# A change to a kernel

A Trainium2 kernel in raw Bass. Each change is traced through the code before it is run; then its result is given, and at the end why.

## The inputs

From the reference program:

~~~python
D_MODEL = 1024
BATCH = 1
SEQ = 256
DEPTH = 2
MIX_WIDTH = D_MODEL
RWKV_WIDTH = MIX_WIDTH // 2
HEAD_SIZE = 64
RWKV_HEADS = RWKV_WIDTH // HEAD_SIZE
DECAY_LORA = 64
AAA_LORA = 64
MV_LORA = 32
GATE_LORA = 128
RWKV_COLS = 3 * RWKV_WIDTH + DECAY_LORA + AAA_LORA + GATE_LORA
POOL_WIDTH = MIX_WIDTH - RWKV_WIDTH
POOL_WINDOWS = (2, 4, 8, 16)
POOL_GROUP = POOL_WIDTH // len(POOL_WINDOWS)
IN_COLS = RWKV_COLS + POOL_WIDTH
GN_EPS = 64e-5
NORM_EPS = 1e-6
N_KEYS = 128
N_EXPERTS = N_KEYS * N_KEYS
PEER_HEADS = 8
PEER_QDIM = 256
PEER_HALF = PEER_QDIM // 2
PEER_TOPK = 16
TOK_BLOCK = 128
N_A_LAYERS = DEPTH // 2
N_B_LAYERS = DEPTH - N_A_LAYERS
D_RNN = D_MODEL
LRU_HEADS = 4
LRU_BLOCK = D_RNN // LRU_HEADS
CONV_WIDTH = 4
LRU_C = 8.0
MLA_HEADS = 16
QK_NOPE = 64
QK_ROPE = 32
V_HEAD = 64
Q_LORA = 384
KV_LORA = 256
ROPE_THETA = 10000.0
Q_BLOCK = 128
ATTN_SCALE = 1.0 / math.sqrt(QK_NOPE + QK_ROPE)
N_EXPERTS_2 = N_KEYS * N_KEYS
PEER_HALF_2 = PEER_QDIM // 2
def setup_inputs(seed=0):
    out = dict(first_inputs(seed))
    for name, value in second_inputs(seed + 1).items():
        if name != "x":
            out[name + "_2"] = value
    return out
def setup_inputs(seed=0):
    import zlib
    import numpy as np
    out = dict(_drawn_inputs(seed))
    spreads = {}
    factors = {'ln1_g': 4.77,
     'w_up': 5.05,
     'a0': 3.014,
     'a_up': 3.254,
     'vres_down': 5.455,
     'vres_mu': 6.845,
     'vres_v0': 5.183,
     'vres_up': 5.301,
     'k_k': 43.416,
     'k_a': 4.692,
     'r_k': 3.383,
     'lnx_g': 23.485,
     'lnx_b': 21.514,
     'pool_scale': 5.471,
     'ln2_g': 3.833,
     'lnf_g': 3.636,
     'norm_mix_g_2': 2.712,
     'norm_ffn_g_2': 3.09,
     'lru_ba_2': 8.0,
     'lru_bx_2': 5.598,
     'kv_ada_b_2': 5.929,
     'kv_norm_g_2': 8.0,
     'mla_kv_latent_g_2': 7.328,
     'mla_q_latent_g_2': 8.0,
     'final_g_2': 7.761}
    for name, (base, spread) in spreads.items():
        noise = np.random.default_rng([zlib.crc32(name.encode()), seed]).standard_normal(out[name].shape)
        drawn = base * np.exp(spread * noise) if base else spread * noise
        out[name] = __import__('jax').numpy.asarray(drawn.astype(out[name].dtype))
    for name, factor in factors.items():
        out[name] = (out[name] * factor).astype(out[name].dtype)
    return out
~~~

## The kernel

This version passes the check below. Parts that the changes do not touch are left out, as marked.

~~~python
from contextlib import ExitStack, contextmanager
import numpy as np
import concourse.bass as bass
from concourse import mybir
F32 = mybir.dt.float32
F32R = mybir.dt.float32r
U32 = mybir.dt.uint32
I32 = mybir.dt.int32
ALU = mybir.AluOpType
ACT = mybir.ActivationFunctionType
AX = mybir.AxisListType
P = 128
T = 256
D = 1024
DC = D // P
TT = T // P
# ... lines 17 to 20 left out
HEADS = 8
# ... lines 22 to 32 left out
RAW = 4
SPL = 2
# ... lines 35 to 58 left out
SEGS = {}
# ... lines 60 to 63 left out
def _plan():
    n = w = 0
    for l in range(4):
# ... lines 67 to 72 left out
        for name, count in mix + [(f"q{l}", 16)]:
            SEGS[name] = (n, count, "w", w)
            n, w = n + count, w + count
        SEGS[f"u{l}"] = (n, KEYS, "u", l)
# ... lines 77 to 80 left out
        SEGS[f"v{l}"] = (n, KEYS, "v", l)
# ... lines 82 to 84 left out
TAKEN = {}
_e = 0
for _name in SEGS:
    TAKEN[_name] = _e
    if _name[0] != "v":
        _e += SEGS[_name][1]
# ... lines 91 to 96 left out
FOLD_STEPS = (3, 5, 7, 9, 11, 13, 14, 15)
BELOW = 64
AT_TAIL, IN_NORM = 2, [0, 2, 2, 4]
FOLDS_BEFORE = [0, 0, 48, 96, 160]
# ... lines 101 to 106 stand in the diff
EB = 4
POOL_FROM, POOL_TO = 2, 4
GATE_BANKS = [4, 6]
GROUPS = T // 8
# ... lines 111 to 125 left out
def in_loops(eng, name, a, b, body):
    tiles_in_loops(eng, SEGS[name][0] + a, b - a, lambda n, j, k, i: body(n, j, k + a, i))
def tiles_in_loops(eng, first, count, body):
    k = 0
    while k < count and first + k < RAW:
# ... lines 131 to 141 left out
class Seen:
    def __init__(self, eng, chain):
        self.eng, self.chain_sem, self.base, self.here = eng, chain, {}, None
    def __call__(self, sem, k=1):
        if self.here is None:
            self.base[sem.name] = self.base.get(sem.name, 0) + k
            self.eng.wait_ge(sem, self.base[sem.name])
        else:
            i, per, got = self.here
            got[sem.name] = got.get(sem.name, 0) + k
            at = self.base.get(sem.name, 0) + got[sem.name]
            self.eng.wait_ge(sem, at if i is None else i * per[sem.name] + at)
    def skip(self, sem, k):
        if self.here is None:
# ... lines 156 to 158 left out
    def link(self, ins, sem=None):
        sem = sem or self.chain_sem
# ... lines 161 to 173 left out
def build(nc, x_in_dram, w_tiles, u_tiles, v_tiles, params, consts, lora, lru_w, mla_w, mla_uv, keys_t, pool_inv,
          positions, out):
    with ExitStack() as ctx:
        def sb(name, shape, dt=F32):
            return ctx.enter_context(nc.sbuf_tensor(name, shape, dt))
        def sem(name):
            return ctx.enter_context(nc.semaphore(name))
        arena = sb("arena", [P, KEYS * T])
        raw = sb("raw", [P, RAW, D])
# ... lines 183 to 190 stand in the diff
        mod_kv = sb("mod_kv", [P, 16])
        gain = sb("gain", [P, DC])
        c_act = sb("c_act", [P, 2, DC])
        acc = sb("acc", [P, D])
        v_first = sb("v_first", [P, G4, T])
        sel = sb("sel", [P, 3, T])
        minus_w = sb("minus_w", [P, T // 2])
        ps = ctx.enter_context(nc.psum_tensor("ps", [P, 8, 512], F32))
# ... lines 199 to 204 left out
        def carve(spec):
            at, got = 0, {}
            for name, shape in spec:
                size = int(np.prod(shape))
                v = arena[:, at:at + size]
# ... lines 210 to 213 left out
                at += size
            assert at <= KEYS * T, at
# ... lines 216 to 218 left out
        def act_slot(k, i):
            if i is None:
                return act_at[:, k // EB, :, k % EB, :]
            return act_at[:, bass.ds(i + k // EB, 1), :, k % EB, :].rearrange("p b q t -> p (b q) t")
# ... lines 223 to 225 left out
        def by_quads(v):
            return v.rearrange("p (q t) -> p q t", t=4)
# ... lines 228 to 250 left out
        ml = carve([("w", (DC, T)), ("ck", (2, T)), ("krz", (2, T)), ("cq", (3, T)), ("uq", (48, P)),
                    ("uk", (16, P)), ("uv", (2, D)), ("late", (4, D)), ("kn", (DC, T)), ("kr", (T,)), ("qn", (DC, T)),
                    ("qr", (4, T)), ("cos", (T,)), ("sin", (T,)), ("ang", (T,)), ("v", (TT, D)), ("mbias", (TT, T)),
                    ("s", (2, 2, TT, T)), ("pT", (2, TT, T)), ("posi", (T,)), ("posf", (T,)), ("posq", (TT,)),
                    ("posqi", (TT,)), ("st", (4, 8)), ("sq", (3, T)), ("rinv", (T,))])
# ... lines 256 to 263 left out
        TK_SLOT = (KEYS - -(-sum(int(np.prod(shape)) for _, shape in choice) // T)) // EB * EB
        SC_SLOT = TK_SLOT - TT * 16 * P // T
        assert SC_SLOT > STEPS + PAIRS + 2 and TK_SLOT > LATE > SC_SLOT + 2 and (LATE + 1) % EB == 0 and KEYS - LATE == GROUPS + 1
        tk = carve([("w", (DC, T)), ("keys", (16, P)), ("q", (16, T)), ("gap", (SC_SLOT * T - 8192,)),
                    ("sc", (TT, 16, P)), *choice])
        sum_sb = carve([("gap", (24 * D,)), ("sum", (TT, D))])["sum"]
        oh1 = sb("oh1", [P, 2, 4, P])
        by_row = sb("by_row", [P, 2 * TT])
        eps = sb("eps", [P, 2])
        root_of_row, rinv_of_row = by_row[:, 0:TT], by_row[:, TT:2 * TT]
        oh2 = sb("oh2", [P, 2, 4, P])
# ... lines 275 to 280 left out
        def late_acc(l, turn, i=None):
            a = FOLD_AT[l][turn]
            if a is None:
                return acc[:, :]
            return arena[:, a:a + D] if i is None else arena[:, bass.ds(i * D + a, D)]
# ... lines 286 to 297 left out
        wa_hi, wa_lo = h_hi, h_lo
# ... lines 299 to 302 left out
        def pooled_sums(g):
            return ps[:, POOL_BANK + g // 2, (g % 2) * T:(g % 2 + 1) * T]
        def pair_bank(bank):
            return ps[:, bank, :].rearrange("p (j g k) -> p j g k", j=2, g=G4)
# ... lines 307 to 312 stand in the diff
        x_in = sem("x_in")
        small_in = sem("small_in")
        c_ready = sem("c_ready")
        folded = sem("folded")
# ... lines 317 to 417 left out
        ranked = sem("ranked")
# ... lines 419 to 432 left out
        def _(sp):
# ... lines 434 to 436 left out
            for k in range(FIRST):
                if k >= RAW:
                    sp.wait_ge(folded, k - RAW + 1)
                sp.dma_start(raw[:, k % RAW, :], w_tiles[ADA[0][0] + k]).then_inc(loaded[k % RAW], 16)
            for name, (first, count, source, s0) in SEGS.items():
                def load(n, j, k, i, name=name, source=source, s0=s0):
                    if i is None and n < RAW:
                        sp.wait_ge(folded, FIRST - RAW + n + 1)
                    elif i is None and name == "out0" and n - RAW < SEGS[name][0]:
                        sp.wait_ge(late0_folded, n - SEGS[name][0] + 16 - RAW + 1)
                    else:
                        sp.wait_ge(lo_done, n - RAW + 1)
                    slot = j % RAW
# ... lines 450 to 455 left out
                    sp.dma_start(raw[:, slot, :], src).then_inc(loaded[slot], 16)
# ... lines 457 to 460 left out
                if name == "in0":
# ... lines 462 to 467 left out
                    for t in range(16):
                        if t < RAW:
                            sp.wait_ge(lo_done, count - RAW + t + 1)
                        else:
                            sp.wait_ge(late0_folded, t - RAW + 1)
                        slot = (count + t) % RAW
                        sp.dma_start(raw[:, slot, :], w_tiles[ADA[0][0] + 32 + t]).then_inc(loaded[slot], 16)
# ... lines 475 to 479 left out
                for k in range(min(RAW, count)):
                    load(first + k, first + k, k, None)
                if count > RAW:
                    in_loops(sp, name, RAW, count, load)
# ... lines 484 to 488 left out
        def _(pool):
            seen = Seen(pool, chains["pool"])
            def fetch_late(l):
                first, count = ADA[l]
                pool.wait_ge(gated, T // 8 * l)
                for t in range(count):
                    if t >= 2:
# ... lines 496 to 501 stand in the diff
                pool.memset(act_slot(LATE, None), 1.0)
                pool.memset(arena[:, (LATE + 1) * T:KEYS * T], 1.0).then_inc(ones_in, 1)
                for m in range(n):
                    if m >= 2:
# ... lines 506 to 511 left out
            def moving_averages(l):
                zp, inv = rk["zp"], rk["inv"]
                pool.wait_ge(taken, TAKEN[f"in{l}"] + SEGS[f"in{l}"][1])
# ... lines 515 to 530 left out
                for a, b in enumerate((pa, pb)):
                    ins = pool.tensor_tensor(b[:, a::2, :], b[:, a::2, :], zp[:, a::2, 16:], ALU.subtract)
# ... lines 533 to 535 left out
            for l in range(4):
# ... lines 537 to 553 left out
                else:
                    pool.dma_start(ml["posi"].bitcast(I32), positions[0:1, :].broadcast_to([P, T])).then_inc(pos_in, 16)
                    for tt in range(TT):
                        pool.dma_start(ml["posqi"][:, tt:tt + 1].bitcast(I32),
                                       positions[0:1, tt * P:(tt + 1) * P].rearrange("a p -> p a")).then_inc(pos_in, 16)
                    a = ml_at("uq")
                    pool.dma_start(arena[:, a:a + 64 * P].rearrange("p (m k) -> p m k", k=P), mla_w).then_inc(small_in, 16)
# ... lines 561 to 566 stand in the diff
        @block.scalar
        def _(act):
            seen = Seen(act, chains["act"])
            def upper(n, j, i, name):
                early = (FIRST if name == "in0" else FIRST + 16) // RAW
                turn = (j // RAW + 1 + early) if i is None else i + (j // RAW + 1 + early)
                act.wait_ge(loaded[j % RAW], turn * 16)
                if j >= SPL:
                    act.wait_ge(tile_used, n - SPL + 1)
                act.copy(t_hi[:, j % SPL, :], raw[:, j % RAW, :]).then_inc(hi_done, 1)
            def ahead(name):
                first = SEGS[name][0]
                upper(first, first, None, name)
                upper(first + 1, first + 1, None, name)
            def uppers_and_squares(name, then):
                first, count = SEGS[name][:2]
                for k in range(2, count):
                    upper(first + k, first + k, None, name)
                    if k >= 3:
                        act.wait_ge(taken, TAKEN[name] + k - 2)
                        square_of(k - 3)
                upper(first + count, first + count, None, then)
                for c in range(count - 3, count):
                    act.wait_ge(taken, TAKEN[name] + c + 1)
                    square_of(c)
            def project(name, take_out, then=None):
                first, count = SEGS[name][:2]
                def step(n, j, k, i):
                    upper(n, j, i, name)
                    take_out(k, j % 2).then_inc(taken, 1)
                tiles_in_loops(act, first + 2, count - 2, step)
                for k in (count - 2, count - 1):
                    act.wait_ge(tile_used, first + k + 1)
                    take_out(k, (first + k) % 2).then_inc(taken, 1)
                    if then:
                        upper(first + k + 2, first + k + 2, None, then)
            def at(k):
# ... lines 604 to 613 left out
            def modulate(shift):
                for c in range(DC):
                    seen(normed)
                    act.activation(h_hi[:, c, :], wide[:, c, :], ACT.Identity, bias=shift[:, c:c + 1]).then_inc(h_up, 1)
            def split_upper(ready):
                for c in range(DC):
                    seen(ready)
                    act.copy(h_hi[:, c, :], wide[:, c, :]).then_inc(h_up, 1)
            def rwkv(l):
                rw, name = rk["rw"], f"in{l}"
                first, count = SEGS[name][:2]
                got, s = TAKEN[name], 2 + l
                quarter = lambda bank, g: ps[:, bank + g // 2, (g % 2) * T:(g % 2 + 1) * T]
                k_k, k_a = pcol(f"k_k{l}"), pcol(f"k_a{l}")
                def beside(p):
                    if p + s == 1:
                        act.wait_ge(taken, got + 1)
                        act.activation(rw[0:64, 12, :], rw[0:64, 12, :], ACT.Tanh).then_inc(lora_in, 1)
                    if p + s == 2:
                        act.wait_ge(taken, got + 2)
                        act.activation(rw[:, 13, :], rw[:, 13, :], ACT.Sigmoid).then_inc(lora_in, 1)
                    if 1 <= p <= 4:
                        g = p - 1
                        act.wait_ge(taken, got + s + p)
# ... lines 638 to 672 left out
                    elif p == 10:
                        of = lambda b: b.rearrange("p g (c t) -> p (g c) t", t=CH)
                        act.wait_ge(decays, 3 * l + 2)
                        act.copy(of(rk["Pprev"])[:, :, 1:], of(rk["Pc"])[:, :, 0:CH - 1]).then_inc(decays, 1)
# ... lines 677 to 682 left out
                for k in range(count):
# ... lines 684 to 686 left out
                    act.wait_ge(tile_used, n + 1)
                    if 14 <= m < 18:
                        act.wait_ge(taken, got + k)
                        act.copy(rk["zp"][:, m - 14, 16:], ps[:, n % 2, 0:T]).then_inc(taken, 1)
# ... lines 691 to 697 left out
                act.copy(pairs(rk["bonus"]), ps[:, 2:4, :]).then_inc(bonus_out, 1)
# ... lines 699 to 724 left out
                for c in range(G4):
                    seen(mix_ready)
                    act.copy(h_hi[:, c, :], wide[:, c, :]).then_inc(h_up, 1)
            def chunks(l):
                def out_of(name, k):
                    act.wait_ge(pe_blk, l * PAIR_STEPS + NTH[name, k] + 1)
                    act.copy(pair_at[k][name], pair_bank(NTH[name, k] % 8)).then_inc(blk_copied, 1)
# ... lines 732 to 734 left out
            def lru():
# ... lines 736 to 766 left out
                for k in range(count):
# ... lines 768 to 770 left out
                    act.wait_ge(tile_used, n + 1)
                    to = lr["rp"][:, k, 3:] if k < 8 else lr["gate"][:, k - 8, :]
                    act.copy(to, ps[:, n % 2, 0:T]).then_inc(taken, 1)
# ... lines 774 to 799 left out
                act.wait_ge(taken, got + 16)
                for c in range(DC):
                    act.activation(lr["gate"][:, c, :], lr["gate"][:, c, :], ACT.Gelu).then_inc(gelu_out, 1)
                ahead("lout")
                split_upper(mix_ready)
            def attention():
                pairs = lambda v, j: v[:, 2 * j:2 * j + 2, :].rearrange("p a t -> p (a t)")
                def take(to, bank):
                    seen(kv_mm)
                    act.copy(to, ps[:, bank, :]).then_inc(kv_out, 1)
# ... lines 810 to 819 left out
                def turned(h):
                    seen(pt_mm)
                    act.copy(ml["pT"][:, h % 2].rearrange("p a t -> p (a t)"), ps[:, 4 + h % 2, :]).then_inc(pt_out, 1)
                def attended(j):
                    seen(av_mm)
                    act.copy(h_hi[:, j, :], ps[:, 6, 0:T]).then_inc(av_up, 1)
# ... lines 826 to 829 left out
                for k in range(3):
                    if k == 0:
                        upper(first + 2, first + 2, None, "dq")
                    act.wait_ge(tile_used, first + k + 1)
                    act.copy(ml["cq"][:, k, :], ps[:, (first + k) % 2, 0:T]).then_inc(taken, 1)
# ... lines 835 to 864 left out
            def modulate_for(which, then):
                first = SEGS[then][0]
# ... lines 867 to 891 left out
            def distances(l, m):
                act.wait_ge(sel_ready, TT * (l + 1))
# ... lines 894 to 906 left out
            def tiles_and_hots(l):
                name = f"u{l}"
                first = SEGS[name][0]
                below = SEGS[f"v{l}"][0]
                for k in range(LATE, KEYS):
# ... lines 912 to 916 left out
                    else:
                        act.wait_ge(tile_used, first + k + 1)
                    act.activation(ps[:, b, 0:T], ps[:, b, 0:T], ACT.Gelu).then_inc(act_up, 1)
                    if k - LATE + 1 < GROUPS:
                        distances(l, k - LATE + 1)
                        weights(l, k - LATE + 1)
            def peer(l):
                project(f"q{l}", lambda k, b: act.copy(tk["q"][:, at(k), :], ps[:, b:b + 1, 0:T]), f"u{l}")
                for tt in range(TT):
                    for b in range(4):
                        seen(score_mm)
                        act.copy(tk["sc"][:, tt, 4 * b:4 * b + 4, :].rearrange("p a k -> p (a k)"),
# ... lines 929 to 950 stand in the diff
                act.wait_ge(gated, GROUPS * (l + 1))
                def upper_gated(k, i, j):
                    act.copy(by_quads(wa_hi[:, j % 4, :]), act_slot(k, i)).then_inc(wah, 1)
                def step(n, j, k, i):
                    upper(n, j, i, name)
                    upper_gated(j - first + 1, i, j + 1)
                upper_gated(0, None, first)
                upper_gated(1, None, first + 1)
                tiles_in_loops(act, first + 1, KEYS - 2, step)
                upper(first + KEYS - 1, first + KEYS - 1, None, name)
                act.wait_ge(tile_used, first + KEYS)
                for tt in range(TT):
                    ins = act.copy(sum_sb[:, tt, 512:1024], ps[:, 3 + 2 * tt, :])
# ... lines 964 to 985 left out
        def _(dve):
# ... lines 987 to 989 left out
            def lower(n, j, name):
                dve.wait_ge(hi_done, n + 1)
                tts(t_lo[:, j % SPL, :], raw[:, j % RAW, :], t_hi[:, j % SPL, :].bitcast(F32),
                    ALU.subtract).then_inc(lo_done, 1)
            def ahead(name):
                first = SEGS[name][0]
                lower(first, first, name)
                lower(first + 1, first + 1, name)
            def lowers(name):
                first, count = SEGS[name][:2]
                tiles_in_loops(dve, first + 2, count - 2, lambda n, j, k, i: lower(n, j, name))
            def at(k):
                return bass.ds(k, 1) if not isinstance(k, int) else slice(k, k + 1)
            def add_products(name, gate, then):
                first, count = SEGS[name][:2]
# ... lines 1005 to 1009 left out
                for k in range(2, count):
                    lower(first + k, first + k, name)
                    take_out(k - 2, (first + k) % 2).then_inc(taken, 1)
                    if k >= 5:
                        link(add_square(k - 4))
                for k in (count - 2, count - 1):
                    dve.wait_ge(tile_used, first + k + 1)
                    take_out(k, (first + k) % 2).then_inc(taken, 1)
                    if k == count - 2:
                        lower(first + count, first + count, then)
                        link(add_square(4))
                        add_square(5).then_inc(squares_added, 1)
                dve.wait_ge(taken, TAKEN[name] + count)
# ... lines 1023 to 1031 left out
            def fold_first(a, b):
                for k in range(a, b):
                    dve.wait_ge(loaded[k % RAW], 16 * (k // RAW + 1))
# ... lines 1035 to 1052 left out
            def fold_late0(count):
                for _ in range(count):
# ... lines 1055 to 1058 left out
                    dve.wait_ge(loaded[place % RAW], 16 * (place // RAW + 1))
# ... lines 1060 to 1073 left out
            def fold_late(l, g, kc, i):
                at = FOLDS_BEFORE[l] * 8 + 64 * g + 16 * (kc // 2 + 1)
                dve.wait_ge(ada_in[kc % 2], at if i is None else i * 64 + at)
# ... lines 1077 to 1115 left out
            def split_lower():
                for c in range(DC):
                    seen(h_up)
                    tts(h_lo[:, c, :], wide[:, c, :], h_hi[:, c, :].bitcast(F32), ALU.subtract).then_inc(h_split, 1)
            def rwkv(l):
# ... lines 1121 to 1138 left out
                def beside(p):
# ... lines 1140 to 1145 left out
                    elif p == 6:
                        seen(kp_in)
                        dve.wait_ge(taken, TAKEN[name] + s + 4)
                        link(tts(kp, kp, k_in, ALU.mult))
                    elif p == 7:
                        dve.wait_ge(taken, TAKEN[name] + s + 6)
                        reach(0)
                        reach(1)
                    elif p == 8:
                        dve.wait_ge(taken, TAKEN[name] + s + 8)
# ... lines 1156 to 1173 left out
                    elif p == 14:
                        tts(rk["B"], rk["B"], Pinv, ALU.mult)
                        if l:
                            seen(vres_out)
                            dve.wait_ge(taken, TAKEN[name] + s + 12)
# ... lines 1179 to 1184 left out
                for k in range(count):
# ... lines 1186 to 1190 left out
                    if not 14 <= m < 18:
                        m = min(m, 14)
                        seen(zm_done)
                        stt(rw[:, m, 1:], ps[:, n % 2, 0:T - 1], mu[:, m:m + 1], rw[:, m, 1:], ALU.mult, ALU.add)\
                            .then_inc(taken, 1)
# ... lines 1196 to 1198 left out
                dve.wait_ge(taken, TAKEN[name] + count)
# ... lines 1200 to 1276 left out
                for g in range(G4):
                    if g % 2 == 0:
                        seen(h_up, 2)
                    stt(h_lo[:, 4 + g, :], pooled_sums(g), pcol(f"pool_scale{l}")[:, g:g + 1],
                        h_hi[:, 4 + g, :].bitcast(F32), ALU.mult, ALU.subtract).then_inc(h_split, 1)
# ... lines 1282 to 1293 left out
                for c in range(G4):
                    seen(h_up)
                    tts(h_lo[:, c, :], wide[:, c, :], h_hi[:, c, :].bitcast(F32), ALU.subtract).then_inc(h_split, 1)
# ... lines 1297 to 1301 left out
            def lru():
# ... lines 1303 to 1306 left out
                def conv(c):
                    dve.wait_ge(taken, got + c + 1)
# ... lines 1309 to 1360 left out
            def attention():
# ... lines 1362 to 1396 left out
                lower(first + 3, first + 3, "dkv")
                norm(pcol("mix_g3"), mods[:, 8:16], mods[:, 0:8], "dq")
                first = SEGS["dq"][0]
                dve.wait_ge(taken, TAKEN["dkv"] + 4)
                squares_of("ck", 2)
                lower(first + 2, first + 2, "dq")
# ... lines 1403 to 1406 left out
                dve.wait_ge(taken, TAKEN["dq"] + 3)
# ... lines 1408 to 1434 left out
                def weights(h):
# ... lines 1436 to 1438 left out
                    for q in range(TT):
                        ins = ts(s[:, q, :], s[:, q, :], st[:, 6 + q:7 + q], None, ALU.mult)
                    ins.then_inc(p_ready, 1)
                def attended(j):
                    seen(av_up)
                    tts(h_lo[:, j, :], ps[:, 6, 0:T], h_hi[:, j, :].bitcast(F32), ALU.subtract).then_inc(h_split, 1)
# ... lines 1445 to 1473 left out
            def look_up(w, part, step):
                h = slice(4 * part, 4 * part + 4)
                if step == 0:
                    return tts(eq, hat[:, w, h].unsqueeze(3).broadcast_to(half_shape),
                               iota[:, 0:TOPK].unsqueeze(1).unsqueeze(1).broadcast_to(half_shape), ALU.is_equal)
# ... lines 1479 to 1484 stand in the diff
                def sel_out(tt):
                    seen(chosen_t)
                    cp(sel[:, :, tt * P:(tt + 1) * P], ps[:, 6 + tt, 0:3 * P].rearrange("p (w t) -> p w t", w=3))
                    odd = ps[:, 6 + tt, 2 * P:3 * P].rearrange("p (m two q) -> p m two q", two=2, q=4)[:, :, 1, :]
                    ts(minus_w[:, tt * P // 2:(tt + 1) * P // 2].rearrange("p (m q) -> p m q", q=4), odd, -1.0, None,
# ... lines 1490 to 1496 stand in the diff
                            src = tk["sc"][:, tt, k, :]
                            link(first8(src, tk["s2"], val[:, k, :], idx[:, k, :]))
                            link(next8(tk["s2"], val[:, k, :], idx[:, k, :]), *([ranked] if tt and k == 15 else []))
                            if tt and k == 4:
# ... lines 1501 to 1517 left out
                        elif k == SOFT:
                            tts(e[:, 2], cs, cs[:, :, 0:1].broadcast_to([P, HEADS, TOPK]), ALU.subtract)\
# ... lines 1520 to 1523 left out
                        elif k < CHOSEN:
                            part, step = divmod(k - LOOK_UP, 3)
                            link(look_up(part // 2, part % 2, step))
                        else:
                            seen(sm_exp)
                            link(dve.tensor_reduce(tk["den"][:, 0, :], e[:, 2], AX.X, ALU.add))
# ... lines 1530 to 1538 stand in the diff
                first = SEGS[name][0]
                def rows(m):
                    return tts(hot_rows(l, m), iota.unsqueeze(1).broadcast_to([P, 8, P]),
                               sel[:, 0, 8 * m:8 * m + 8].unsqueeze(2).broadcast_to([P, 8, P]),
                               ALU.is_equal).then_inc(hot, 1)
# ... lines 1544 to 1549 left out
                def activated(k):
                    b = (first + k) % 2
                    dve.wait_ge(act_up, (KEYS - LATE) * l + k - LATE + 1)
                    dve.wait_ge(gated, GROUPS * l + k - LATE)
                    tts(act_slot(k, None), by_quads(ps[:, b, 0:T]), act_slot(k, None), ALU.mult).then_inc(taken, 1)
                def gate(m):
                    dve.wait_ge(gates_t, GROUPS * l + m + 1)
                    dve.wait_ge(taken, TAKEN[name] + LATE + m + 1)
                    view = act_quads[:, :, 2 * m:2 * m + 2, :].rearrange("p b q x -> p q b x")
                    bank = GATE_BANKS[m % 2]
# ... lines 1560 to 1572 stand in the diff
                        columns(m + 1)
                    if k + 2 < KEYS:
                        lower(first + k + 2, first + k + 2, name)
                    else:
                        lower(SEGS[f"v{l}"][0], SEGS[f"v{l}"][0], f"v{l}")
# ... lines 1578 to 1583 left out
            def experts_out(l):
                name = f"v{l}"
                first = SEGS[name][0]
                g2 = mods[:, 40:48]
                def lower_gated(k, s, i, j):
                    dve.wait_ge(wah, k + (1 + KEYS * l))
                    tts(by_quads(wa_lo[:, j % 4, :]), act_slot(s, i), by_quads(wa_hi[:, j % 4, :].bitcast(F32)),
                        ALU.subtract).then_inc(wal, 1)
                def step(n, j, k, i):
                    if j > first:
                        lower(n, j, name)
                    lower_gated(k + 1, j - first + 1, i, j + 1)
                lower_gated(0, 0, None, first)
                if l == 3:
                    step(first, first, 0, None)
                    tiles_in_loops(dve, first + 1, KEYS - 2, lambda n, j, k, i: step(n, j, k + 1, i))
                else:
                    groups = ADA[l + 1][1] // 8
                    def steps(a, count, g, i):
                        for k in range(count):
                            s = a + k
                            if i is None:
                                step(first + s, first + s, s, None)
                            else:
                                step(i * 16 + (first + s), first + s, i * 16 + s, i * 4)
# ... lines 1609 to 1613 left out
                    if groups == 6:
                        steps(16, 16, 1, None)
                        tiles_in_loops(dve, first + 32, 16, lambda n, j, k, i: step(n, j, k + 32, i))
# ... lines 1617 to 1620 left out
                        tiles_in_loops(dve, first + 112, KEYS - 1 - 112, lambda n, j, k, i: step(n, j, k + 112, i))
# ... lines 1622 to 1626 left out
                lower(first + KEYS - 1, first + KEYS - 1, name)
                dve.wait_ge(tile_used, first + KEYS)
                for tt in range(TT):
# ... lines 1630 to 1674 left out
        def _(pe):
            seen = Seen(pe, None)
            mm = pe.matmul
            def products(name, a=0, b=None, fresh=False, chunks=range(DC), midway=None):
                first, count = SEGS[name][:2]
                def step(n, j, k, i, fresh=False):
                    pe.wait_ge(lo_done if fresh else hi_done, n + 1)
                    if not (TAKEN[name] == 0 and i is None and k < 2):
                        pe.wait_ge(taken, k + (TAKEN[name] - 1))
                    o = ps[:, j % 2, 0:T]
                    hi = t_hi[:, j % SPL, :].rearrange("p (c m) -> p c m", c=DC)
                    lo = t_lo[:, j % SPL, :].rearrange("p (c m) -> p c m", c=DC)
                    for m, c in enumerate(chunks):
                        if fresh:
                            if midway and m == DC // 2:
                                midway()
                            seen(h_split)
                        mm(o, hi[:, c, :], h_hi[:, c, :], start=(m == 0), stop=False)
                        mm(o, hi[:, c, :], h_lo[:, c, :], start=False, stop=False)
                        if fresh:
                            ins = mm(o, lo[:, c, :], h_hi[:, c, :], start=False, stop=(m == DC - 1))
                    if not fresh:
                        pe.wait_ge(lo_done, n + 1)
                        for c in range(DC):
                            ins = mm(o, lo[:, c, :], h_hi[:, c, :], start=False, stop=(c == DC - 1))
                    ins.then_inc(tile_used, 1)
                if fresh and TAKEN[name] == 0:
                    step(first, first, 0, None, True)
                    step(first + 1, first + 1, 1, None)
                    a = 2
                elif fresh:
# ... lines 1706 to 1711 stand in the diff
                             start=True, stop=True)
                ins.then_inc(row_turned, 1)
            def late_sums(l, a, b, bank):
                for turn in range(a, b):
                    column_sums(late_acc(l, turn), bank, FOLD_ORDER[l][turn])
            def row_squares(c, bank=2):
                seen(squares)
                for tt in range(TT):
                    ins = mm(ps[:, bank + 2 * tt, 0:1], wide[:, c, tt * P:(tt + 1) * P], ones[:, 0:1], start=(c == 0),
# ... lines 1721 to 1723 left out
            def spread_rows():
                seen(rinv_rows)
                for tt in range(TT):
                    ins = pe.transpose(ps[:, 2, tt * P:(tt + 1) * P], rinv_of_row[:, tt:tt + 1].broadcast_to([P, P]), ident)
                ins.then_inc(rinv_wide, 1)
            def keep_clock(n, bank):
                for _ in range(n):
                    mm(ps[:, bank, 0:T], ident, cst[:, 0:2, :].rearrange("p a k -> p (a k)"), start=True, stop=True)
            def squares_of_out(name):
                seen(squares_added)
                for c in (0, 6, 7):
                    if c:
                        pe.wait_ge(squares, DC * NORMS_BEFORE[name] + c + 1)
                    for tt in range(TT):
                        ins = mm(ps[:, 2 + 2 * tt, 0:1], wide[:, c, tt * P:(tt + 1) * P], ones[:, 0:1], start=(c == 0),
# ... lines 1739 to 1741 left out
            def latent_squares(n):
                seen(lat_squares)
                for c in range(n):
                    ins = mm(ps[:, 2, 0:T], ones, ml["sq"][:, c, :], start=(c == 0), stop=(c == n - 1))
                ins.then_inc(lat_sums, 1)
            def head_sum(src, bank, done, ready=None):
                for b in range(2):
                    if ready:
                        seen(ready)
                    mm(ps[:, bank + b, :], head_ones, src[:, 2 * b:2 * b + 2, :].rearrange("p g t -> p (g t)"),
                       start=True, stop=True).then_inc(done, 1)
            def by_token(src, bank):
                for g in range(G4):
                    for tt in range(TT):
                        at = tt * HEADS + 2 * g
                        ins = mm(ps[:, bank, at:at + 2], src[:, g, tt * P:(tt + 1) * P], head_ones[:, 0:P:CH],
                                 start=True, stop=True)
                return ins
            def by_head(src, bank):
                wide_of = src.rearrange("p g t -> p (g t)").rearrange("p (a c) -> p a c", c=P)
                for g in range(G4):
                    for tt in range(TT):
# ... lines 1764 to 1766 left out
            def rwkv(l):
                rw, lw, name, s = rk["rw"], rk["lora"], f"in{l}", 2 + l
                products(name, 0, s + 2, fresh=True)
                pe.wait_ge(small_in, SMALL[f"mix{l}"])
                seen(lora_in, 2)
                for m in range(8):
                    mm(ps[:, 2 + m // 2, (m % 2) * T:(m % 2 + 1) * T], lw[:, m, :], rw[:, 12, :], start=True, stop=True)
                for m in range(4):
                    ins = mm(ps[:, 6 + m // 2, (m % 2) * T:(m % 2 + 1) * T], lw[:, 8 + m, :], rw[:, 13, :],
                             start=True, stop=True)
                ins.then_inc(lora_mm, 1)
                products(name, s + 2, s + 5)
                if l:
                    pe.wait_ge(dec_out, 2)
                    for m in range(4):
                        ins = mm(ps[:, 2 + m // 2, (m % 2) * T:(m % 2 + 1) * T], lw[:, 12 + m, :], rw[:, 14, :],
                                 start=True, stop=True)
                    ins.then_inc(vres_mm, 1)
                products(name, s + 5, s + 6)
# ... lines 1786 to 1788 left out
                products(name, s + 6, s + 11)
                seen(kk_inv)
                by_head(rk["y"], 4).then_inc(kk_wide, 1)
                products(name, s + 11, s + 13)
# ... lines 1793 to 1804 left out
                pe.wait_ge(taken, TAKEN[name] + SEGS[name][1])
# ... lines 1806 to 1940 left out
            def attention():
# ... lines 1942 to 1959 left out
                def scores(j):
# ... lines 1961 to 1964 left out
                    for q in range(TT):
                        for h in (2 * j, 2 * j + 1):
                            a = 64 * (h % 2)
                            mm(ps[:, h % 4, q * T:(q + 1) * T], ml["qn"][a:a + 64, j, q * P:(q + 1) * P],
                               ml["kn"][a:a + 64, j, :], start=True, stop=False)
                        for h in (2 * j, 2 * j + 1):
                            r = 32 * (h % 4)
                            ins = mm(ps[:, h % 4, q * T:(q + 1) * T], ml["qr"][r:r + 32, h // 4, q * P:(q + 1) * P],
                                     ml["kr"][r:r + 32, :], start=False, stop=True)
                    ins.then_inc(sc_mm, 1)
                def turn_weights(h):
# ... lines 1976 to 1978 left out
                    for kt in range(TT):
                        for q in range(TT):
# ... lines 1981 to 1983 left out
                def attend(j):
# ... lines 1985 to 1987 left out
                    for kt in range(TT):
                        for h in (2 * j, 2 * j + 1):
                            a = 64 * (h % 2)
                            ins = mm(ps[a:a + 64, 6, 0:T], ml["v"][:, kt, 64 * h:64 * h + 64], ml["pT"][:, h % 2, kt, :],
                                     start=(kt == 0), stop=(kt == 1))
                    ins.then_inc(av_mm, 1)
                products("dkv", 0, 1, fresh=True)
                late_sums(3, AT_TAIL, IN_NORM[3], 5)
                products("dkv", 1)
                late_sums(3, 4, 6, 3)
                products("dq", 0, 1, fresh=True)
                latent_squares(2)
                products("dq", 1)
# ... lines 2001 to 2030 left out
            def peer(l):
                products(f"q{l}", fresh=True)
                pe.wait_ge(keys_in, 16 * (l + 1))
                pe.wait_ge(taken, TAKEN[f"q{l}"] + 16)
                for tt in range(TT):
                    for b in range(4):
                        if tt:
                            seen(score_out)
                        for k in range(4):
                            hp = 4 * b + k
                            ins = mm(ps[:, 2 + b, k * P:(k + 1) * P], tk["q"][:, hp, tt * P:(tt + 1) * P],
                                     tk["keys"][:, hp, :], start=True, stop=True)
                        ins.then_inc(score_mm, 1)
                seen.skip(score_out, 4)
# ... lines 2045 to 2057 stand in the diff
                        pe.wait_ge(gated, GROUPS * l + m - 1)
                    for made, qs in ((hot, range(POOL_FROM)), (pooled, range(POOL_FROM, POOL_TO)),
                                     (weighted, range(POOL_TO, 8))):
                        seen(made)
                        for q in qs:
                            o = ps[:, GATE_BANKS[b] + q // 4, :].rearrange("p (e t) -> p e t", t=4)
                            ins = mm(o[:, :, q % 4], hot_rows(l, m)[:, q, :].bitcast(F32),
                                     hot_cols[b][:, q, :], start=True, stop=True)
                    ins.then_inc(gates_t, 1)
                for m in range(GROUPS):
                    products(f"u{l}", LATE + m, LATE + m + 1)
                    gate(m)
                products(f"u{l}", KEYS - 1, KEYS)
                first = SEGS[f"v{l}"][0]
                def step(n, j, k, i):
                    pe.wait_ge(hi_done, n + 1)
                    pe.wait_ge(wal, k + (1 + KEYS * l))
                    b = j % 4
                    one, last = (i is None and k == 0), (i is None and k == KEYS - 1)
                    parts = [(tt, half, slice(half * 512, (half + 1) * 512)) for tt in range(TT) for half in range(2)]
                    for tt, half, cols in parts:
                        mm(ps[:, 2 + 2 * tt + half, :], wa_hi[:, b, tt * P:(tt + 1) * P], t_hi[:, j % SPL, cols],
                           start=one, stop=False)
                    for tt, half, cols in parts:
                        mm(ps[:, 2 + 2 * tt + half, :], wa_lo[:, b, tt * P:(tt + 1) * P], t_hi[:, j % SPL, cols],
                           start=False, stop=False)
                    pe.wait_ge(lo_done, n + 1)
                    for tt, half, cols in parts:
                        ins = mm(ps[:, 2 + 2 * tt + half, :], wa_hi[:, b, tt * P:(tt + 1) * P], t_lo[:, j % SPL, cols],
                                 start=False, stop=last)
                    ins.then_inc(tile_used, 1)
                step(first, first, 0, None)
                if l < 3:
                    tiles_in_loops(pe, first + 1, BELOW - 1, lambda n, j, k, i: step(n, j, k + 1, i))
                    pe.wait_ge(late_folded, FOLDS_BEFORE[l + 1] + 8)
                    late_sums(l + 1, 0, 1, 1)
                    tiles_in_loops(pe, first + BELOW, KEYS - 1 - BELOW, lambda n, j, k, i: step(n, j, k + BELOW, i))
                    step(first + KEYS - 1, first + KEYS - 1, KEYS - 1, None)
                else:
                    tiles_in_loops(pe, first + 1, KEYS - 1, lambda n, j, k, i: step(n, j, k + 1, i))
# ... lines 2098 to 2100 left out
                for m in range(4):
# ... lines 2102 to 2107 left out
                    for c in range(2):
                        for tt in range(TT):
# ... lines 2110 to 2114 left out
            for l in range(4):
# ... lines 2116 to 2129 left out
                if l < 2:
                    products(name, fresh=True, chunks=(4, 5, 6, 7, 0, 1, 2, 3), midway=lambda: sums_between(l))
                else:
                    products(name, fresh=True)
# ... lines 2134 to 2261 left out
~~~

## The check

Each version is built for the chip and then run in the instruction-level simulator with its race detector on. The run must end, and the outputs must be finite and agree with the reference within bounds. A version can fail by a data race, a semaphore race, a deadlock, NaN or inf, wrong values, a read of memory that it has not written, or a refusal by the build. The simulator fills memory that was never written with NaN and refuses most reads of bytes that still belong to an earlier tile.

## Change 1, to the kernel above

~~~diff
--- before.py
+++ after.py
@@ -101,6 +101,9 @@
 RANK_KEYS, PAIRS, RANK_PAIRS, SOFT, LOOK_UP, CHOSEN = 0, 16, 18, 30, 31, 43
 STEPS = 44
 LATE = TT * STEPS + 7
+POOL_LOWERS = TT * STEPS // 2
+def by_pool(k):
+    return k % 2 == 1 and k < TT * STEPS
 SMALL = {"mix0": 64, "mix1": 128, "mix2": 144, "mix3": 176}
 NORMS_BEFORE = {"out0": 1, "out1": 3, "lout": 6, "wo": 8}
 HSPLIT = {"ffn0": 3, "ffn1": 6, "ffn2": 9, "ffn3": 13, "wo": 11}
@@ -183,8 +186,9 @@
         t_hi = sb("t_hi", [P, SPL, D], F32R)
         t_lo = sb("t_lo", [P, SPL, D], F32R)
         x = sb("x", [P, DC, T])
-        h_hi = sb("h_hi", [P, DC, T], F32R)
-        h_lo = sb("h_lo", [P, DC, T], F32R)
+        h_both = sb("h_both", [P, DC, 2, T], F32R)
+        h_hi, h_lo = h_both[:, :, 0, :], h_both[:, :, 1, :]
+        mark = sb("mark", [P, 1])
         par = sb("par", [P, NPAR])
         cst = sb("cst", [P, 4, P])
         mods = sb("mods", [P, 48])
@@ -307,6 +311,9 @@
         loaded = [sem(f"loaded{k}") for k in range(RAW)]
         hi_done = sem("hi_done")
         lo_done = sem("lo_done")
+        lo_by_pool = sem("lo_by_pool")
+        lifted = sem("lifted")
+        copied = sem("copied")
         tile_used = sem("tile_used")
         taken = sem("taken")
         par_in = sem("par_in")
@@ -496,6 +503,13 @@
                         pool.wait_ge(late_folded, FOLDS_BEFORE[l] + t - 1)
                     tile = 8 * FOLD_ORDER[l][t // 8] + t % 8
                     pool.dma_start(fold_bufs[t % 2], w_tiles[first + tile]).then_inc(ada_in[t % 2], 16)
+            def lower_halves(l):
+                first = SEGS[f"u{l}"][0]
+                for k in range(1, TT * STEPS, 2):
+                    j = first + k
+                    pool.wait_ge(hi_done, j + 1)
+                    pool.tensor_tensor(t_lo[:, j % SPL, :], raw[:, j % RAW, :], t_hi[:, j % SPL, :].bitcast(F32),
+                                       ALU.subtract).then_inc(lo_by_pool, 1)
             def middle_hots(l):
                 n = T // 8
                 pool.wait_ge(sel_ready, TT * (l + 1))
@@ -561,6 +575,7 @@
                     pool.dma_start(ml["uv"], mla_uv).then_inc(small_in, 16)
                 pool.wait_ge(h_split, DC * HSPLIT[f"ffn{l}"])
                 pool.dma_start(tk["keys"], keys_t[l]).then_inc(keys_in, 16)
+                lower_halves(l)
                 middle_hots(l)
                 if l < 3:
                     fetch_late(l + 1)
@@ -929,22 +944,27 @@
                                  ps[:, 2 + b, :]).then_inc(score_out, 1)
                 name = f"u{l}"
                 first = SEGS[name][0]
-                def gelu(k, i, b):
-                    act.activation(act_slot(k, i), by_quads(ps[:, b, 0:T]), ACT.Gelu).then_inc(taken, 1)
+                def gelu(k):
+                    act.wait_ge(taken, TAKEN[name] + k + 1)
+                    act.activation(act_slot(k, None), act_slot(k, None), ACT.Gelu).then_inc(lifted, 1)
                 for k in range(2, LATE + 2):
+                    if k == SC_SLOT + 2:
+                        seen(ranked)
+                    act.wait_ge(tile_used, first + k - 1)
+                    act.copy(act_slot(k - 2, None), by_quads(ps[:, (first + k) % 2, T:2 * T])).then_inc(copied, 1)
                     upper(first + k, first + k, None, name)
                     if k in (SOFT + 3, STEPS + SOFT + 3):
                         seen(sm_in)
                         act.activation(tk["e"][:, 2], tk["e"][:, 2], ACT.Exp).then_inc(sm_exp, 1)
-                    if k == SC_SLOT + 2:
-                        seen(ranked)
-                    gelu(k - 2, None, (first + k) % 2)
+                    if k > 2:
+                        gelu(k - 3)
                     if k in (SOFT + 2, STEPS + SOFT + 2):
                         act.preload_act_table(ACT.Exp)
                     if k == LATE - 1:
                         distances(l, 0)
                     elif k == LATE:
                         weights(l, 0)
+                gelu(LATE - 1)
                 tiles_and_hots(l)
                 name = f"v{l}"
                 first = SEGS[name][0]
@@ -1479,6 +1499,18 @@
                 if step == 1:
                     return tts(eq, eq, two(idf, w, h).unsqueeze(2).broadcast_to(half_shape), ALU.mult)
                 return dve.tensor_reduce(e[:, w, h], eq, AX.X, ALU.add)
+            def sum_of_tile(l, k):
+                j = SEGS[f"u{l}"][0] + k
+                if k >= 2:
+                    dve.wait_ge(copied, LATE * l + k - 1)
+                    slot = act_slot(k - 2, None)
+                    tts(slot, by_quads(ps[:, j % 2, 0:T]), slot, ALU.add).then_inc(taken, 1)
+                if k and by_pool(k - 1):
+                    dve.wait_ge(lo_by_pool, POOL_LOWERS * l + k // 2)
+                    dve.memset(mark[:, :], 0.0).then_inc(lo_done, 1)
+            def lower_of_tile(l, k):
+                if not by_pool(k):
+                    lower(SEGS[f"u{l}"][0] + k, SEGS[f"u{l}"][0] + k, f"u{l}")
             def choose(l):
                 name = f"u{l}"
                 first = SEGS[name][0]
@@ -1490,7 +1522,7 @@
                        ALU.mult).then_inc(sel_ready, 1)
                 for tt in range(TT):
                     for k in range(STEPS):
-                        lower(first + STEPS * tt + k, first + STEPS * tt + k, name)
+                        sum_of_tile(l, STEPS * tt + k)
                         if k < PAIRS:
                             if k % 4 == 0:
                                 seen(score_out)
@@ -1530,9 +1562,11 @@
                             link(dve.reciprocal(tk["den"][:, 1, :], tk["den"][:, 0, :]))
                             tts(e[:, 2], e[:, 2], tk["den"][:, 1, :].unsqueeze(2).broadcast_to([P, HEADS, TOPK]),
                                 ALU.mult).then_inc(chosen, 1)
+                        lower_of_tile(l, STEPS * tt + k)
                 a = TT * STEPS
                 for k in range(a, a + 4):
-                    lower(first + k, first + k, name)
+                    sum_of_tile(l, k)
+                    lower_of_tile(l, k)
                 sel_out(1)
             def gates(l):
                 name = f"u{l}"
@@ -1560,13 +1594,15 @@
                     tts(view, ps[:, bank:bank + 2, :].rearrange("p q (b x) -> p q b x", x=4 * EB),
                         view, ALU.mult).then_inc(gated, 1)
                 for k in range(TT * STEPS + 4, LATE + 2):
-                    lower(first + k, first + k, name)
+                    sum_of_tile(l, k)
+                    lower_of_tile(l, k)
                     if k == TT * STEPS + 4:
                         dve.wait_ge(sel_ready, TT * (l + 1))
                         columns(0)
                     elif k == TT * STEPS + 5:
                         rows(0)
                 dve.wait_ge(ones_in, l + 1)
+                dve.wait_ge(lifted, LATE * (l + 1))
                 for k in range(LATE, KEYS - 1):
                     m = k - LATE
                     if m + 1 < GROUPS:
@@ -1706,6 +1742,25 @@
                     step(first, first, 0, None, True)
                     a = 1
                 in_loops(pe, name, a, b or count, step)
+            def merged(l, a, b):
+                name, first = f"u{l}", SEGS[f"u{l}"][0]
+                def step(n, j, k, i):
+                    pe.wait_ge(hi_done, n + 1)
+                    pe.wait_ge(taken, k + (TAKEN[name] - 1))
+                    hi = t_hi[:, j % SPL, :].rearrange("p (c m) -> p c m", c=DC)
+                    lo = t_lo[:, j % SPL, :].rearrange("p (c m) -> p c m", c=DC)
+                    for c in range(DC):
+                        mm(ps[:, j % 2, :], hi[:, c, :], h_both[:, c, :, :].rearrange("p a t -> p (a t)"),
+                           start=(c == 0), stop=False)
+                    if by_pool(j - first):
+                        at = POOL_LOWERS * l + (j - first) // 2 + 1
+                        pe.wait_ge(lo_by_pool, at if i is None else i * 2 + at)
+                    else:
+                        pe.wait_ge(lo_done, n + 1)
+                    for c in range(DC):
+                        ins = mm(ps[:, j % 2, 0:T], lo[:, c, :], h_hi[:, c, :], start=False, stop=(c == DC - 1))
+                    ins.then_inc(tile_used, 1)
+                in_loops(pe, name, a, b, step)
             def column_sums(src, bank, g):
                 for m in range(8):
                     ins = mm(ps[:, bank, 8 * g + m:8 * g + m + 1], src[:, m * P:(m + 1) * P], ones[:, 0:1],
@@ -2045,13 +2100,13 @@
                 marks = [(STEPS * tt + CHOSEN + 2, tt) for tt in range(TT)]
                 a = 0
                 for b, k in marks:
-                    products(f"u{l}", a, b)
+                    merged(l, a, b)
                     a = b
                     seen(chosen)
                     for w in range(3):
                         ins = pe.transpose(ps[:, 6 + k, w * P:(w + 1) * P], tk["e"][:, w].rearrange("p h k -> p (h k)"), ident)
                     ins.then_inc(chosen_t, 1)
-                products(f"u{l}", a, LATE)
+                merged(l, a, LATE)
                 def gate(m):
                     b = m % 2
                     if m >= 2:
~~~

### Trace

1. Hunks in order.
 - Constants: `POOL_LOWERS` = 44; `by_pool(k)` holds for odd k below 88. STEPS = 44, LATE = 95.
 - Buffers: `h_hi`, `h_lo` become strided halves of `h_both` [P, 8, 2, 256]; `mark` [P, 1] is new.
 - Semaphores `lo_by_pool`, `lifted`, `copied`.
 - Pool: `lower_halves` writes `t_lo` for odd u tiles, before `middle_hots`.
 - ACT: copies `ps[.., T:2*T]` to `act_slot`, gelu becomes in-place one trip later, `seen(ranked)` moves up.
 - DVE: `sum_of_tile` adds PSUM to the slot and increments `taken`; a `mark` memset stands in for `lo_done`; `lower_of_tile` moves to the end of each step; a wait on `lifted`.
 - PE: `merged` replaces `products` for tiles 0..94, using all 512 columns of banks 0 and 1.

2. Buffers. Is the 512-column moving operand legal? `h_both[:, c, :, :].rearrange("p a t -> p (a t)")` is 2*256 contiguous elements. The Trainium skill's TensorE page allows a moving operand of 128x512 and an output of one 2 KiB bank, 512 fp32. The total size of h is unchanged and `mark` is 4 bytes per partition, so space hardly grows. Printed users index `h_hi[:, c, :]` or `wa_hi[:, j % 4, :]`, which remain 256 contiguous elements. Users in the left-out lines cannot be checked.

3. PSUM arithmetic. `start=(c == 0)` on the 512-wide matmul clears the bank's bits and writes both halves. Trips c=1..7 add: columns 0:T collect hi*h_hi, T:2T collect hi*h_lo. The lo matmuls, `start=False`, add lo*h_hi to 0:T. Lower plus upper half is the old three-term sum. Does the upper half, never closed by its own `stop`, matter? The skill's PSUM page says `last_mm` behaves as 0x0, and the last matmul in the same bank does carry stop. The value is complete when `tile_used` increments.

4. Pool's counts. `for k in range(1, TT * STEPS, 2)` makes 44 increments per layer, equal to `POOL_LOWERS`. PE, tile 1: at = 44l + 1. Tile 87: 44l + 44. Inside a loop `i * 2 + at`: four tiles a trip contain two odd ones. Can the static `by_pool(j - first)` be false in a later trip? The ranges are 0..44, 45..88 and 89..94. The last odd tile in the second is 87 < 88; tile 88 is even; 89..94 are at or above 88 in every trip. Parity survives steps of 4. The predicate holds.

5. `lo_done` sequence. DVE at step 0: lower tile 0. Step 1: nothing lowered. Step 2: sum of tile 0, wait `lo_by_pool` >= 44l + 1, memset increments for tile 1, then lower tile 2. Step 88: `by_pool(87)`, wait 44l + 44, mark for 87, then lower 88. Step 89 has `by_pool(88)` false. Order is therefore tile order, all increments from DVE, so `products` and SP still read right totals. SP refills a raw slot only after `lo_done` n-3, which follows Pool's completed read.

6. `t_lo` reuse. Pool at tile j waits `hi_done` j+1; `upper(j)` waited `tile_used` >= j-1, so tile j-2, the last reader of that slot, has finished. At k=1 the prior writer was DVE for q's last tile, also consumed. `raw` is loaded because `upper` waited `loaded`. Pool's operands are all SBUF, which GpSimd may touch, and no Pool instruction of `lower_halves` reads another's output, so the core-to-core warning does not bite.

7. Two `mark` memsets on DVE without a link: ordered? The one at step k is followed by lower k; PE for even tile k waits `lo_done` n+1, covering both; `tile_used` then lets ACT increment `copied` for tile k, and DVE's step k+2 waits for that before its memset. Ordered through the round trip.

8. Slot life cycle, tile 0. ACT at k=2 waits `tile_used` first+1, copies bank (first+2)%2 = tile 0's bank into slot 0, `copied` 1. DVE step 2 waits 95l + 1, adds, `taken`. ACT at k=3 waits `taken` TAKEN+1, gelu(0). PE tile 2 waits TAKEN+1, hence after both readers of its bank; ACT and DVE read one after the other, so no bank collision. The add has one PSUM and one SBUF input, which the PSUM page permits. Middle, tile 42: copy at k=44, sum at step 44, gelu at k=45. Last, tile 94: copy at k=96, DVE step 96 (`range(92, 97)`), then `gelu(LATE - 1)` after the loop. `copied` and `lifted` each total 95 per layer, matching both waits.

9. Slot overwrites. The first write of a slot was gelu after `upper`, whose `tile_used` bound was n-1; the copy waits the same number explicitly. At SC_SLOT the copy is the first write over `sc`, and `seen(ranked)` now precedes it. Slots up to 94 stay below TK_SLOT, asserted above LATE. Keys and q at slots 8..31 are read by score matmuls, which PE issues before u tile 0.

10. Cycles. ACT trip k needs DVE step k-1 (gelu k-3); DVE step k needs ACT's copy at trip k and tile k-1 of Pool. ACT's copy at trip k needs PE tile k-2, lowered at step k-2 or by Pool after trip k-2's upper. PE tile k-2 needs `taken` for k-4, step k-2. All point backwards.
 - `ranked` comes at step 59; the assert puts SC_SLOT above 62, so ACT waits at trip 65 or later.
 - Exp: ACT at trip 33 needs `sm_in` of step 30; DVE's step 43 needs `sm_exp`.
 - `chosen`: step 43 increments, PE waits after tile 44, lowered at the end of step 44; `chosen_t` is next used by `sel_out(0)`, whose call site is in lines left out near `tt and k == 4`, step 48. Step 48 needs copied tile 46, after PE's transposes, which need no more of DVE.
 - Second round: chosen at 87, PE waits after tile 88, lowered at step 88; `sel_out(1)` follows step 91.
 - `distances(l, 0)` at trip 94 needs `sel_ready` after step 91, reachable with trip 91.

11. Pool's later work. `middle_hots` waits `sel_ready` TT*(l+1), later than step 91, while `lower_halves` ends with tile 87; nothing before that needs Pool's hots. `dve.wait_ge(lifted, ...)` stands after step 96, so gelu(94) already has its `taken`; gates then multiply finished activations.

12. `taken` sources. q's 16 come from ACT; u's now from DVE only (`sum_of_tile`, then `activated`). DVE's first follows ACT's `copied`, which follows q's increments, so counts cannot mix.

13. Weighing. Counts, banks and slot lifetimes all agree, and no cycle appears. The riskiest new access is Pool's write of `t_lo`, closed by `pool.wait_ge(hi_done, j + 1)` through `upper`'s `tile_used` wait, with PE's `lo_by_pool` wait on the reading side. What remains is hidden use of `h_hi` as a whole tensor and treatment of the open upper half. The forecast is that the version passes.

Verdict before the run: it passes the check (chance of passing: 82 in 100).

### Result

The version passed the check. It also gave the right result on a Trainium2 chip.

## Why change 1 passed

A near version was refused by the build:

~~~text
AssertionError: tensor_tensor: in0 and in1 cannot both be in PSUM; an instruction reads at most one non-scalar input from PSUM (copy one to SBUF first)
  line 1001, in build: @block.vector
  line 1690, in _: choose(l)
  line 1522, in choose: beside_tile(l, STEPS * tt + k)
  line 1503, in beside_tile: tts(act_slot(k - 2, None), by_quads(ps[:, b, 0:T]), by_quads(ps[:, b, T:2 * T]), ALU.add)\
~~~

From that version to this one (the hunks that bear on the fault; 3 others are left out):

~~~diff
--- before.py
+++ after.py
@@ -314,5 +314,5 @@
         lo_by_pool = sem("lo_by_pool")
         lifted = sem("lifted")
-        summed = sem("summed")
+        copied = sem("copied")
         tile_used = sem("tile_used")
         taken = sem("taken")
@@ -946,7 +946,11 @@
                 first = SEGS[name][0]
                 def gelu(k):
-                    act.wait_ge(summed, LATE * l + k + 1)
+                    act.wait_ge(taken, TAKEN[name] + k + 1)
                     act.activation(act_slot(k, None), act_slot(k, None), ACT.Gelu).then_inc(lifted, 1)
                 for k in range(2, LATE + 2):
+                    if k == SC_SLOT + 2:
+                        seen(ranked)
+                    act.wait_ge(tile_used, first + k - 1)
+                    act.copy(act_slot(k - 2, None), by_quads(ps[:, (first + k) % 2, T:2 * T])).then_inc(copied, 1)
                     upper(first + k, first + k, None, name)
                     if k in (SOFT + 3, STEPS + SOFT + 3):
@@ -1496,17 +1500,16 @@
                     return tts(eq, eq, two(idf, w, h).unsqueeze(2).broadcast_to(half_shape), ALU.mult)
                 return dve.tensor_reduce(e[:, w, h], eq, AX.X, ALU.add)
-            def beside_tile(l, k):
-                name, j = f"u{l}", SEGS[f"u{l}"][0] + k
+            def sum_of_tile(l, k):
+                j = SEGS[f"u{l}"][0] + k
                 if k >= 2:
-                    b = j % 2
-                    dve.wait_ge(tile_used, j - 1)
-                    tts(act_slot(k - 2, None), by_quads(ps[:, b, 0:T]), by_quads(ps[:, b, T:2 * T]), ALU.add)\
-                        .then_inc(taken, 1)
-                    dve.sem_inc(summed, 1)
+                    dve.wait_ge(copied, LATE * l + k - 1)
+                    slot = act_slot(k - 2, None)
+                    tts(slot, by_quads(ps[:, j % 2, 0:T]), slot, ALU.add).then_inc(taken, 1)
                 if k and by_pool(k - 1):
                     dve.wait_ge(lo_by_pool, POOL_LOWERS * l + k // 2)
-                    dve.memset(mark, 0.0).then_inc(lo_done, 1)
+                    dve.memset(mark[:, :], 0.0).then_inc(lo_done, 1)
+            def lower_of_tile(l, k):
                 if not by_pool(k):
-                    lower(j, j, name)
+                    lower(SEGS[f"u{l}"][0] + k, SEGS[f"u{l}"][0] + k, f"u{l}")
             def choose(l):
                 name = f"u{l}"
~~~

The easiest place to break is the sum of the tile's two halves. `merged` leaves hi*h_hi plus lo*h_hi in columns `0:T` of bank `j % 2`, and hi*h_lo in `T:2 * T`, so both addends start in PSUM.

The near version added them directly: `by_quads(ps[:, b, 0:T]), by_quads(ps[:, b, T:2 * T])`. The build refused it at that line with "in0 and in1 cannot both be in PSUM". The message states the rule. The Trainium skill's PSUM page agrees: a VectorE instruction may take at most one tensor input from PSUM, and the chip reads a second one as zeros, which here would lose the h_lo term.

This version has ScalarE run `act.copy(act_slot(k - 2, None), by_quads(ps[:, (first + k) % 2, T:2 * T])).then_inc(copied, 1)`. VectorE then waits `dve.wait_ge(copied, LATE * l + k - 1)` and computes `tts(slot, by_quads(ps[:, j % 2, 0:T]), slot, ALU.add)`, with one input in each memory.

That wait also keeps the two engines' reads of one bank apart. PE's `taken` wait holds back the next matmul into the bank until the sum is done. `copied`, `taken` and `lifted` each advance 95 times per layer for tiles 0 to 94.

The trace in hindsight. The forecast was right. Step 8 decided it: copy, sum and gelu for tiles 0, 42 and 94, and "The add has one PSUM and one SBUF input", the rule that the near version broke. 

The recount gives 44 Pool lowers, ranges 0..44, 45..88 and 89..94, and 95 `copied` and 95 `lifted` per layer.

Step 4's "four tiles a trip" rests on the left-out loop bodies. Step 10's `sel_out(0)` call at step 48 rests on left-out lines, as the trace said. Step 2 could not see every user of `h_hi`. The pass settles all three for the checker, along with step 13's doubt about the upper half without its own `stop`; the right result on the chip bears out the values there.

To carry over. When a change splits a matmul's sum over two column ranges of a PSUM bank and adds them on VectorE, check that at most one tensor input of the add is in PSUM. Then check that the copy of the other half is waited for before the add, and the add before the bank is written again.
